# A change to a kernel

A Trainium2 kernel in raw Bass. Each change is traced through the code before it is run; then its result is given, and at the end why.

## The inputs

From the reference program:

~~~python
D_MODEL = 1024
BATCH = 1
SEQ = 512
DEPTH = 2
DEC_BATCH = 8
DEC_SEQ = 8
PAST_LEN = 256
PAGE_SIZE = 128
SSD_HEADS = 6
SSD_HEAD_DIM = 64
SSD_INNER = SSD_HEADS * SSD_HEAD_DIM
SSD_GROUPS = 2
SSD_STATE = 128
SSD_CONV = 4
SSD_CONV_DIM = SSD_INNER + 2 * SSD_GROUPS * SSD_STATE
SSD_CHUNK = 64
GLA_HEADS = 4
GLA_HEAD_K = 32
GLA_HEAD_V = 64
GLA_DK = GLA_HEADS * GLA_HEAD_K
GLA_DV = GLA_HEADS * GLA_HEAD_V
GLA_GATE_RANK = 16
GLA_TAU = 16.0
GLA_CHUNK = 16
ATT_HEADS = 6
ATT_HEAD_DIM = 64
ATT_DIM = ATT_HEADS * ATT_HEAD_DIM
DILATION_PATTERNS = ((128, 1), (512, 4), (2048, 16))
ATT_MAX_WINDOW = 2048
ATT_KEYS = DILATION_PATTERNS[0][0] // DILATION_PATTERNS[0][1] + 1
ATT_Q_BLOCK = 64
D_MIX = SSD_INNER + GLA_DV + ATT_DIM
IN_SPLITS = (SSD_INNER, SSD_CONV_DIM, SSD_HEADS,
             GLA_DK, GLA_DK, GLA_DV, GLA_DV, GLA_GATE_RANK,
             ATT_DIM, ATT_DIM, ATT_DIM)
D_IN_PROJ = sum(IN_SPLITS)
D_FF = ((8 * D_MODEL // 3 + 127) // 128) * 128
~~~

The reference program's inputs, by name, type and shape:

~~~text
x_prompt: float32 [1, 512, 1024]
x_sample: float32 [8, 8, 1024]
c_prompt: float32 [1, 1024]
c_sample: float32 [8, 1024]
state_ssd: float32 [2, 8, 6, 64, 128]
state_ssd_conv: float32 [2, 8, 3, 896]
state_gla: float32 [2, 8, 4, 32, 64]
cache_attn_k: float32 [2, 8, 256, 6, 64]
cache_attn_v: float32 [2, 8, 256, 6, 64]
w_in: float32 [2, 1024, 3222]
w_out: float32 [2, 1024, 1024]
ssd_conv_w: float32 [2, 4, 896]
ssd_conv_b: float32 [2, 896]
ssd_dt_bias: float32 [2, 6]
ssd_a_log: float32 [2, 6]
ssd_d: float32 [2, 6]
ssd_norm_w: float32 [2, 384]
gla_w_gate: float32 [2, 16, 128]
gla_b_gate: float32 [2, 128]
gla_norm_w: float32 [2, 64]
norm_w: float32 [2, 3, 1024]
w_mod: float32 [2, 1024, 9216]
b_mod: float32 [2, 9216]
ffn1_w_in: float32 [2, 1024, 5632]
ffn1_w_out: float32 [2, 2816, 1024]
ffn2_w_in: float32 [2, 1024, 5632]
ffn2_w_out: float32 [2, 2816, 1024]
norm_f: float32 [1024]
~~~

## The kernel

This version passes the check below. Parts that the changes do not touch are left out, as marked.

~~~python
import math
from contextlib import ExitStack
import concourse.bass as bass
from concourse import mybir
F32 = mybir.dt.float32
F32R = mybir.dt.float32r
I32 = mybir.dt.int32
ALU = mybir.AluOpType
ACT = mybir.ActivationFunctionType
AX = mybir.AxisListType
D = 1024
DEPTH = 2
SEQ = 512
NB, NI = 8, 8
TS = NB * NI
T = SEQ + TS
HALF = T // 2
P = 128
# ... lines 19 to 32 left out
AH, AD = 6, 64
AI = AH * AD
NJ = AH * AD // P
NCH = SEQ // P
NTT = NCH + 1
NEG = -1e30
splits = (SI, CT * P, SH, GH * GK, GH * GK, GDV, GDV, RANK, AI, AI, AI)
# ... lines 40 to 64 left out
def projection_groups():
    out = []
    for u, (kind, c0, width) in enumerate(IN_UNITS):
        nth = sum(1 for k, _, _ in IN_UNITS[:u] if k == kind)
        if kind in ("av", "gv"):
            out += [(u, kind, "token", t, nth) for t in range(NTT)]
# ... lines 71 to 88 left out
def program(nc, A, O):
    ctx = ExitStack()
    with ctx:
# ... lines 92 to 98 left out
        def sem(name):
            if name not in stage_sems:
                stage_sems[name] = stage_ctx.enter_context(nc.semaphore(name))
            return stage_sems[name]
# ... lines 103 to 123 left out
        tri8 = sb("tri8", [TS, TS])
# ... lines 125 to 130 left out
        PS = ctx.enter_context(nc.psum_tensor("PS", [P, 8, 512], F32))
        MASKS = (("levm", 8 * P), ("nwin", SEQ), ("ndec", PAST + TS), ("rmask", T), ("hmask", GDV), ("bd64", P), ("gts", P),
                 ("tri", P))
# ... lines 134 to 140 left out
        nwin, ndec, rmask, hmask, bd64, gts, tri = [mask(n) for n, _ in MASKS[1:]]
# ... lines 142 to 174 left out
        IN_W = DT * T + (CT * (T + CONV - 1) + CT * NB * (NI + CONV - 1) + CT * (CONV - 1 + NB * (CONV - 1))) \
            + 2 * T + NJ * T + NTT * AI + T + NTT * GDV + 2 * (DT * T + P - TS)
# ... lines 177 to 198 left out
        def unit_kind(n):
# ... lines 200 to 205 left out
            half, r = divmod(m, HF + DT)
# ... lines 207 to 217 left out
        def load_unit(e, n, i=0):
# ... lines 219 to 223 left out
            dst = slot_view(wslot, n).rearrange("p (k n) -> p k n", n=w)
            if kind[0] == "up":
                v = dram_rows(A[f"ffn{kind[1]}_w_in"], l).rearrange("p k (g n) -> p k g n", g=2)
                for g in range(2):
                    e.dma_start(dst[:, g * DT:(g + 1) * DT], v[:, :, g, bass.ds((kind[2] * HF + kind[3] + 2 * i) * P, P)])\
# ... lines 229 to 233 left out
            elif kind[0] == "in" and IN_UNITS[kind[1]][0] == "lr":
                for a, b, c0 in ((0, DT_AT, O_LR), (DT_AT, w, O_DT)):
                    e.dma_start(dst[:, :, a:b], dram_rows(A["w_in"], l)[:, :, c0:c0 + b - a]).then_inc(w_ready[n % 2], 16)
# ... lines 237 to 241 left out
            for a, b in ((0, cut), (cut, k)):
                e.dma_start(dst[:, a:b], v[:, k0 + a:k0 + b, bass.ds(c0, w)]).then_inc(w_ready[n % 2], 16)
# ... lines 244 to 288 left out
        def load_mod(e, l, dst, t, k0, k1):
            return e.dma_start(dst, dram_rows(A["w_mod"], l)[:, k0:k1, bass.ds(t * P, MW)])
# ... lines 291 to 351 left out
        with ExitStack() as st:
            N_SETUP_MODS = 2 * DT // MODC + 1
            xin, wm, xsq, cin, nfr, prow = scoped(
                st, "setup", [(NTT, D), (4, DT * MW), (DT, T), (1, D), (1, P), (2 * DEPTH, P)])
            own(st, "opening_weights", [P, X_BASE + 3 * XW + 2 * SLOT - NTT * D - 4 * DT * MW - DT * T - D - P - 2 * DEPTH * P])
# ... lines 357 to 383 left out
            def _(e):
# ... lines 385 to 397 left out
                link(e.affine_select(out=tri[:], in_=ones[:], compare_op=ALU.is_ge, fill=0.0,
# ... lines 399 to 412 left out
            def _(e):
# ... lines 414 to 418 left out
                for lay in range(DEPTH):
                    rows, crow = prow[:, 2 * lay, :], prow[:, 2 * lay + 1, :]
                    def load(dst, src):
                        e.dma_start(dst, src).then_inc(sem("params_loaded"), 16)
# ... lines 423 to 446 left out
            def _(e):
# ... lines 448 to 453 left out
                e.wait_ge(s_in, 16 * NTT)
# ... lines 455 to 494 left out
            def _(e):
# ... lines 496 to 513 left out
                for k in range(7):
# ... lines 515 to 517 left out
                    link(e.tensor_tensor(levm[:, 1 + k, :], t0, tri[:], ALU.mult))
                link(e.tensor_tensor(levm[:, 1, :], levm[:, 1, :], ident[:], ALU.add))
                link(e.tensor_scalar(t0, xf, float(NI), None, ALU.is_lt))
                link(e.tensor_tensor(tri8[:], tri[0:TS, 0:TS], t0[0:TS, 0:TS], ALU.mult))
# ... lines 522 to 641 left out
        def tail_dve(e, q, m, banks, first_done, second_done, opening, before=lambda: None):
# ... lines 643 to 674 left out
        def ffn_block(l, q, k, m_gate, n0, next_units, pending):
# ... lines 676 to 678 left out
            if True:
# ... lines 680 to 757 left out
                with nc.Block(no_gpsimd_drain=True) as block:
# ... lines 759 to 946 left out
                    def _(e):
# ... lines 948 to 961 left out
                        def copy(g, m, dst, bank, done):
# ... lines 963 to 965 left out
                            e.activation(dst, PS[:, bank, 0:HALF], ACT.Copy).then_inc(snap, 1)
# ... lines 967 to 1332 left out
        for l in range(DEPTH):
# ... lines 1334 to 1348 left out
            (dt_x, dt_abs, dt_pos, dt_one, dt_ln, dt_eq, dt_, a_) = [tiny[:, i, 0:NTT * SH] for i in range(8)]
            bias6, alog6, dcol, te = tiny[:, 8, 0:SH], tiny[:, 9, 0:SH], tiny[:, 10, 0:NJ], tiny[:, 11, 0:SH]
            dec, decN, d6 = tiny[:, 11, 8:8 + 2 * SH], tiny[:, 12, 0:NJ * NB], tiny[:, 13, 0:SH]
# ... lines 1352 to 1355 left out
            akT, av = scoped(att_in, "att_in", [(NJ, T), (NTT, AI)])
            gla_in2 = gla_in.enter_context(ExitStack())
            glr, gv = scoped(gla_in2, "gla_in", [(1, T), (NTT, GDV)])
# ... lines 1359 to 1391 left out
            W, kEt, wg = carve(mix_t, [(GH, SEQ), (NTT, P), (1, P)])
# ... lines 1393 to 1417 left out
            group_of_tile = {g[4] - NJ: n for n, g in enumerate(groups) if g[1] == "zx"}
            ATT_FROM = last_group[max(u for u, x in enumerate(IN_UNITS) if x[0] in ("aqk", "av"))] + 1
            CONV_ORDER = [g[4] - NJ for g in groups if g[1] == "zx" and g[4] >= NJ]
            CIN_AT = 6
            def conv_of(s):
                i, odd = divmod(s - CIN_AT - 2, 2)
# ... lines 1424 to 1427 left out
            def group_at(s):
                n, part = divmod(s - DENSE_LAG, 2)
                return (ATT_FROM + n, part) if n >= 0 and ATT_FROM + n < NG else (None, 0)
            with nc.Block(no_gpsimd_drain=True) as block:
                @block.sync
                def _(e):
                    for dst, name in ((bias6, "ssd_dt_bias"), (alog6, "ssd_a_log"), (d6, "ssd_d")):
                        e.dma_start(dst, A[name][bass.ds(l, 1)].to_broadcast([P, SH])).then_inc(sem("ssd_params"), 16)
# ... lines 1436 to 1441 left out
                    for n in range(u_in + 2, u_out + 2):
                        if n == u_in + 4:
                            clear_retired(e)
                        if n == u_in + 11:
# ... lines 1446 to 1455 left out
                            for t in range(NTT):
                                for m in range(ATT_FROM - 2 * NTT + t, ATT_FROM, NTT):
                                    e.wait_ge(kept_by[m], kept_no[m])
                                if t < NCH:
                                    dst = O["v_p"][bass.ds(l, 1), 0, t * P:(t + 1) * P].rearrange("a t h d -> (a t) (h d)")
                                else:
                                    dst = O["v_s"][bass.ds(l, 1)].rearrange("a b i h d -> (a b i) (h d)")
                                e.dma_start(dst, av[0:P if t < NCH else TS, t, :]).then_inc(sem("v_stored"), 16)
                        load_unit(e, n)
                    e.wait_ge(sem("gla_stored"), 16 * 2 * GH)
                    e.wait_ge(sem("v_stored"), 16 * NTT)
# ... lines 1467 to 1477 left out
                def _(e):
# ... lines 1479 to 1498 left out
                    def gate_in():
# ... lines 1500 to 1506 left out
                        for c in range(NTT):
                            nt = P if c < NCH else TS
                            ins = e.matmul(PS[0:nt, 6, c * SH:(c + 1) * SH], glr[DT_AT:DT_AT + SH, c * P:c * P + nt],
# ... lines 1510 to 1564 left out
                    def gla_sample_out():
# ... lines 1566 to 1572 left out
                        for h in range(GH):
                            p2, h2 = divmod(h, 2)
# ... lines 1575 to 1599 left out
                    def scores(u):
                        h, i = divmod(u, NCH)
# ... lines 1602 to 1614 left out
                    def values(u):
                        h, i = divmod(u, NCH)
# ... lines 1617 to 1680 left out
                def keep(e, n, on_scalar):
# ... lines 1682 to 1684 left out
                    def move(dst, src, f=None, scale=1.0):
                        if on_scalar:
                            return e.activation(dst, src, ACT.Copy if f is None else f, scale=scale)
                        if scale != 1.0:
                            return e.tensor_scalar(dst, src, scale, None, ALU.mult)
                        return e.tensor_copy(dst, src)
                    nt = P if c < NCH else TS
                    if kind == "aqk":
                        ins = move(halves((aqT if m < NJ else akT)[:, m % NJ, :]), bank2(b))
# ... lines 1694 to 1703 left out
                    elif kind in ("av", "gv"):
                        width = IN_UNITS[u][2]
                        dst = av[0:nt, c, m * width:(m + 1) * width] if kind == "av" else gv[0:nt, c, :]
                        ins = move(dst, PS[0:nt, b, 0:width])
# ... lines 1708 to 1718 left out
                def _(e):
# ... lines 1720 to 1739 left out
                    def o_copy(u):
                        h, i = divmod(u, NCH)
# ... lines 1742 to 1824 left out
                def _(e):
# ... lines 1826 to 1906 left out
                    def dt_out():
# ... lines 1908 to 1920 left out
                        e.scalar_tensor_tensor(out=by_head(a_), in0=by_head(dt_), scalar=-1.0, in1=bc(alog6, 1, NTT),
# ... lines 1922 to 2082 left out
                        if s in (1, 4):
                            gla_norm(s // 4)
                        if s == CIN_AT:
                            e.wait_ge(sem("gla_stored"), 16 * 2 * GH)
                            e.wait_ge(sem("cin_turned"), 1)
                            e.tensor_copy(Us[:, :, :, 0:CONV - 1],
                                          PS[:, 7, 0:CT * NC3].rearrange("p (c b r) -> p c b r", c=CT, b=NB))\
                                .then_inc(sem("cin_kept"), 1)
                        if conv_of(s) is not None:
                            taps(conv_of(s))
            scope.close()
            gla_in2.close()
            end_stage()
            scope = ExitStack()
            ring, qbd, KT, Sd, PTd, ktok, rows = scoped(
                scope, "dec", [(4, 2, AI), (NJ, 2, P), (2, NJ, PAST), (NJ, PAST + TS), (NJ, 3 * P), (2, AI), (1, CT * P)])
            (h0T, xdt, Bt, Gm, E_, EC, cbm, xdE, xdEs, ST, Btm, aexp, yb) = scoped(
                scope, "ssd", [(2, SI), (2, SI), (2, SG * SN), (2, SH * P), (2, SH, P), (2, SH, P), (SG, P),
# ... lines 2101 to 2106 stand in the diff
            dec_scores, new_scores = PSf[:, 0:NJ * PAST], PSf[:, NJ * PAST:NJ * (PAST + TS)]
            ring_loaded = [sem(f"ring_loaded{i}") for i in range(4)]
            ORD = [0, 1, 2, NCH, 3]
            NP_ = len(ORD)
            NK = 2 * NP_
            KEYS_AT = [(0, 1), (2, 3), (4, 5), (6, 7)]
            NKB = len(KEYS_AT)
            VALUES_AT = {NK - 3: (0, 1), NK - 2: (2, 3, 4), NK - 1: (5, 6, 7)}
            NEW_BANKS = (2, 3, 0)
            ssd_stored = sem("ssd_stored")
            def prompts_before(p):
                return sum(1 for c in ORD[:p] if c < NCH)
            def tok(c):
                return (slice(c * P, (c + 1) * P), P) if c < NCH else (slice(SEQ, T), TS)
            with nc.Block(no_gpsimd_drain=True) as block:
                @block.sync
                def _(e):
                    def cache(name, b):
                        return A[name][bass.ds(l, 1), b].rearrange("a (s p) h d -> p (a s) (h d)", p=P)
                    for b in range(4):
                        e.dma_start(ring[:, b], cache("cache_attn_k", b)).then_inc(ring_loaded[b], 16)
                    clear_retired(e)
                    for t in range(NTT):
                        e.wait_ge(sem("ktok_kept"), t + 1)
                        if t < NCH:
# ... lines 2132 to 2138 stand in the diff
                    e.dma_start(O["conv_s"][bass.ds(l, 1)].rearrange("a b r n -> (a b r) n"),
                                rows[CONV - 1:NTAIL, :]).then_inc(sem("rows_stored"), 16)
# ... lines 2141 to 2146 stand in the diff
                    for b in range(NB):
                        if b < 4:
                            e.wait_ge(sem("ky_turned"), b + 5)
                        else:
                            e.wait_ge(sem("v_used"), b - 3)
                        e.dma_start(ring[:, b % 4], cache("cache_attn_v", b)).then_inc(ring_loaded[b % 4], 16)
                    for b in range(NB):
                        e.wait_ge(sem("ssd_new"), b + 1)
                        e.dma_start(O["ssd_s"][bass.ds(l, 1), b].rearrange("a (j t) p n -> (t p) (a j) n", t=2),
                                    h0n[:, b]).then_inc(ssd_stored, 16)
# ... lines 2157 to 2164 stand in the diff
                    e.memset(qbd[:], 0.0).then_inc(sem("qbd_zero"), 1)
                    e.memset(ST[:, 0, :], 0.0).then_inc(sem("ssd_zero"), 1)
                @block.tensor
                def _(e):
                    def turn_x(p):
                        c = ORD[p]
                        s, n = tok(c)
                        if p >= 2:
                            e.wait_ge(sem("ssd_state"), 2 * prompts_before(p - 1))
                        for j in range(NJ):
                            ins = e.transpose(PS[0:n, 7, j * P:(j + 1) * P], xc[:, j, s], ident[:])
                        ins.then_inc(sem("x_turned"), 1)
                    def segments(k):
                        p, g = divmod(k, 2)
                        c = ORD[p]
                        s, n = tok(c)
                        gt = gts[:] if c < NCH else gt8[:]
                        gm = Gm[:, p % 2, :].rearrange("p (h t) -> p h t", t=P)[0:n, g * R3:(g + 1) * R3, 0:n]
                        e.wait_ge(sem("gm_ready"), p + 1)
                        if k >= 1:
                            e.wait_ge(sem("ssd_exps"), k)
                            e.wait_ge(sem("cbm_ready"), k)
                        if g == 1 and p >= 1:
                            e.wait_ge(sem("y_kept"), p)
                        e.matmul(PS[0:n, 4, 0:R3 * n], gt, gm, start=True, stop=True)
                        e.matmul(PS[0:n, 6, R3 * P:R3 * P + n], xc[:, 3 + g, s], xc[:, 5 + g, s], start=True, stop=True)
                        e.matmul(PS[:, 5, 0:R3 * n], ones[0:n, :], gm, start=True, stop=True)
                        if c == NCH and g == 0:
                            e.matmul(PS[0:n, 5, 200:200 + SH], gt, a_[0:n, NCH * SH:NTT * SH], start=True, stop=True)
                            e.wait_ge(sem("aexp_ready"), 1)
                            for j in range(NJ):
                                e.matmul(PS[:, 5, 208 + j * NB:208 + (j + 1) * NB],
                                         aexp[0:TS, 2 * j:2 * j + 2, :].rearrange("p a b -> p (a b)"), bsel[:],
                                         start=True, stop=True)
                        e.transpose(PS[0:n, 5, R3 * P:R3 * P + P], xc[:, 3 + g, s], ident[:]).then_inc(sem("seg_done"), 1)
                    def outputs(p):
                        c = ORD[p]
                        s, n = tok(c)
                        e.wait_ge(sem("xdt_ready"), p + 1)
                        e.wait_ge(sem("ssd_parts"), 2 * p + 2)
                        if p >= 1:
                            e.wait_ge(sem("y_kept"), p)
                        if 1 <= c < NCH:
                            e.wait_ge(sem("ssd_state"), 2 * c)
                        if c == 0:
                            e.wait_ge(sem("ssd_zero"), 1)
                        for h in range(SH):
                            j, h2 = divmod(h, 2)
                            o = PS[h2 * 64:(h2 + 1) * 64, 6, j * n:(j + 1) * n]
                            e.matmul(o, xdt[0:n, p % 2, h * SP_:(h + 1) * SP_], E_[0:n, p % 2, h, 0:n],
                                     start=(c < NCH or j == 0), stop=False, skip_group_check=True)
                            if c < NCH:
                                ins = e.matmul(o, ST[:, c % 2, h * SP_:(h + 1) * SP_], EC[:, p % 2, h, :], start=False,
                                               stop=True, skip_group_check=True)
                        if c < NCH:
                            ins.then_inc(sem("y_done"), 1)
                    def local(p):
                        if p + 1 < NP_:
                            e.wait_ge(sem("xdt_ready"), p + 2)
                        for g in range(SG):
                            ins = e.matmul(PS[:, 7, g * R3 * SP_:(g + 1) * R3 * SP_], Bt[:, p % 2, g * SN:(g + 1) * SN],
                                           xdE[:, g * R3 * SP_:(g + 1) * R3 * SP_], start=True, stop=True)
                        ins.then_inc(sem("ssd_local"), 1)
                    def turn_h0(b):
                        if b == 0:
                            e.wait_ge(sem("dec_pt_kept"), NJ)
                            e.wait_ge(sem("h0_loaded"), 16 * NB)
                        if b >= 2:
                            e.wait_ge(sem("h0T_kept"), b - 1)
                        for j in range(NJ):
                            ins = e.transpose(PS[:, 2 + b % 2, j * P:(j + 1) * P], h0n[:, b, j, :], ident[:])
                        ins.then_inc(sem("h0_turned"), 1)
                    def old_state_out(p, b):
                        e.wait_ge(sem("h0T_kept"), b + 1)
                        for h in range(SH):
                            j, h2 = divmod(h, 2)
# ... lines 2241 to 2245 left out
                    def new_states(half):
                        if half == 0:
                            e.wait_ge(sem("batches_ready"), 1)
                            e.wait_ge(sem("dec_pt_kept"), NJ)
# ... lines 2250 to 2253 left out
                        for h in range(SH):
                            j, h2 = divmod(h, 2)
                            g = h // R3
# ... lines 2257 to 2260 left out
                    def turn_ktok(t):
                        nt = P if t < NCH else TS
                        if t >= 2:
                            e.wait_ge(sem("ktok_kept"), t - 1)
                        for j in range(NJ):
                            ins = e.transpose(PS[0:nt, t % 2, j * P:(j + 1) * P], akT[:, j, t * P:t * P + nt], ident[:])
# ... lines 2267 to 2287 left out
                    def scores(b):
                        if b == 0:
                            e.wait_ge(sem("ktok_kept"), NTT)
# ... lines 2291 to 2293 left out
                        for j in range(NJ):
# ... lines 2295 to 2297 left out
                    def scores_of_new():
                        for j in range(NJ):
# ... lines 2300 to 2303 left out
                    def turn_p(j):
                        e.wait_ge(sem("dec_p_ready"), j + 1)
                        e.transpose(PS[:, j, 0:P], Sd[:, j, 0:P], ident[:])
                        e.transpose(PS[:, j, P:2 * P], Sd[:, j, P:2 * P], ident[:])
                        e.transpose(PS[0:TS, j, 2 * P:3 * P], Sd[:, j, PAST:PAST + TS], ident[:])\
                            .then_inc(sem("dec_pt_turned"), 1)
                    def values_of_new():
                        e.wait_ge(sem("dec_pt_kept"), NJ)
                        for j in range(NJ):
                            e.matmul(PS[:, 1, j * P:(j + 1) * P], av[0:TS, NCH, j * P:(j + 1) * P],
                                     PTd[0:TS, j, 2 * P:3 * P], start=(j == 0), stop=False, skip_group_check=True)
                    def values(b):
                        e.wait_ge(ring_loaded[b % 4], 16 * (2 + b // 4 + 1))
                        for j in range(NJ):
                            for s in range(2):
                                at = j * P + b * 16
                                ins = e.matmul(PS[:, 1, at:at + 16], ring[:, b % 4, s, j * P:(j + 1) * P],
                                               PTd[:, j, s * P + b * 16:s * P + (b + 1) * 16], start=False,
                                               stop=(b == NB - 1 and s == 1), skip_group_check=True)
                        ins.then_inc(sem("v_used"), 1)
                    turn_x(0)
                    segments(0)
                    for t in range(NTT):
                        turn_ktok(t)
                        if t == 1:
# ... lines 2329 to 2359 stand in the diff
                                local(p)
                            else:
                                for b in range(NB):
                                    if 2 <= b + 1 < NB:
                                        turn_h0(b + 1)
                                    old_state_out(p, b)
                    def y_sums(h):
                        for g in range(SG):
                            ins = e.matmul(PS[:, 4 + 2 * h + g, 0:HALF], ones[:], halves(xc[:, 2 * g, :])[:, h, :],
                                           start=True, stop=True)
                        ins.then_inc(sem("y_sumsq"), 1)
                    e.wait_ge(sem("ssd_exps"), NK)
                    e.wait_ge(sem("y_summed"), 3)
                    y_sums(0)
                    new_states(1)
                    e.wait_ge(sem("ssd_state"), 2 * NCH)
                    e.wait_ge(sem("dec_o_kept"), 2)
                    for j in range(NJ):
                        ins = e.transpose(PS[:, 1, j * P:(j + 1) * P], ST[:, NCH % 2, j * P:(j + 1) * P], ident[:])
                    ins.then_inc(sem("st_turned"), 1)
                    e.wait_ge(sem("y_summed"), NP_)
                    e.wait_ge(sem("y_kept"), NP_)
                    y_sums(1)
                @block.scalar
                def _(e):
                    def exps(k):
                        p, g = divmod(k, 2)
                        c = ORD[p]
                        _, n = tok(c)
                        hs = slice(g * R3, (g + 1) * R3)
                        e.wait_ge(sem("seg_done"), k + 1)
# ... lines 2391 to 2393 left out
                        e.activation(E_[0:n, p % 2, hs, 0:n], PS[0:n, 4, 0:R3 * n].rearrange("p (h t) -> p h t", t=n), ACT.Exp)
                        e.activation(EC[:, p % 2, hs, 0:n], PS[:, 5, 0:R3 * n].rearrange("p (h t) -> p h t", t=n), ACT.Exp)
                        if c == NCH and g == 0:
                            e.activation(te[0:n, :], PS[0:n, 5, 200:200 + SH], ACT.Exp)
                            e.activation(decN, PS[:, 5, 208:208 + NJ * NB], ACT.Exp)
                        e.activation(Bt[0:n, p % 2, g * SN:(g + 1) * SN], PS[0:n, 5, R3 * P:R3 * P + P], ACT.Copy)\
# ... lines 2400 to 2412 left out
                        e.activation(h0T[:, b % 2, :], PS[:, 2 + b % 2, 0:SI], ACT.Copy).then_inc(sem("h0T_kept"), 1)
                    def squares(p):
                        s, n = tok(ORD[p])
                        e.wait_ge(sem("y_gated"), p + 1)
                        e.activation(xc[:, 0:NJ, s], zT[:, :, s], ACT.Square).then_inc(sem("y_squares"), 1)
                    e.preload_act_table(ACT.Exp)
                    for k in range(NK):
                        p, g = divmod(k, 2)
                        exps(k)
                        if k == 0:
                            e.wait_ge(sem("rows_turned"), 1)
                            e.activation(rows[0:NTAIL, 0:512], PS[0:NTAIL, 2, :], ACT.Copy).then_inc(sem("rows_kept"), 1)
                            e.activation(rows[0:NTAIL, 512:CT * P], PS[0:NTAIL, 3, 0:CT * P - 512], ACT.Copy)\
                                .then_inc(sem("rows_kept"), 1)
                        for b in KEYS_AT[k] if k < NKB else ():
                            keep_keys(b)
                        if g == 1 and p >= 1:
                            squares(p - 1)
# ... lines 2431 to 2437 stand in the diff
                                             accum_out=rsumd[:, j:j + 1]).then_inc(sem("dec_exps"), 1)
                    e.preload_act_table(ACT.Sqrt)
                    def y_root(h):
                        e.wait_ge(sem("y_sumsq"), h + 1)
                        for g in range(SG):
                            e.activation(halves(xc[:, 3 + g, :])[:, h, :], PS[:, 4 + 2 * h + g, 0:HALF], ACT.Sqrt,
                                         scale=float(SG) / SI, bias=epsc[:])
                    e.wait_ge(sem("v_used"), NB)
                    for h2 in range(2):
                        r = slice(h2 * AD, (h2 + 1) * AD)
                        e.activation(aqT[r, :, SEQ:T].rearrange("p j (b i) -> p j b i", i=NI),
                                     PS[r, 1, 0:SI].rearrange("p (j b i) -> p j b i", j=NJ, i=16)
# ... lines 2450 to 2457 stand in the diff
                    for kt in READY:
                        e.wait_ge(sem("dec_o_kept"), 2)
                        e.activation(mix_tile(0, kt), mix[:, kt, :], ACT.Copy).then_inc(sem("mix_hi"), 1)
                    e.wait_ge(sem("st_turned"), 1)
                    e.activation(stT[:], PS[:, 1, 0:SI].rearrange("p (j n) -> p j n", n=P), ACT.Copy)\
                        .then_inc(sem("stT_kept"), 1)
                    y_root(1)
                @block.vector
                def _(e):
                    link = Link(e, "dec_step")
                    def heads(x):
                        return x.rearrange("p (h q) -> p h q", q=SP_)
                    def steps(p):
                        c = ORD[p]
                        _, n = tok(c)
                        if p >= 2:
                            e.wait_ge(sem("seg_done"), 2 * (p - 1))
                        e.tensor_tensor(Gm[:, p % 2, :].rearrange("p (h t) -> p h t", t=P)[0:n, :, 0:n],
                                        bc(tri[:] if c < NCH else tri8[:], 1, SH),
                                        bc(a_[0:n, c * SH:(c + 1) * SH], 2, n), ALU.mult).then_inc(sem("gm_ready"), 1)
                    def times_dt(p):
                        c = ORD[p]
                        _, n = tok(c)
                        e.wait_ge(sem("x_turned"), p + 1)
                        if p >= 2:
# ... lines 2483 to 2497 stand in the diff
                            e.wait_ge(sem("ssd_local"), prompts_before(p))
                        end = E_[0:n, p % 2, hs, P - 1:P].to_broadcast([n, R3, SP_]) if c < NCH else bc(te[0:n, hs], 2, SP_)
                        e.tensor_tensor(heads((xdE if c < NCH else xdEs)[0:n, half]), heads(xdt[0:n, p % 2, half]), end,
                                        ALU.mult).then_inc(sem("ends_used"), 1)
                        if c < NCH:
                            at = (p % 2) * SH + g * R3
                            e.tensor_copy(dec[:, at:at + R3].unsqueeze(2), EC[:, p % 2, hs, P - 1:P])\
                                .then_inc(sem("decay_kept"), 1)
                        e.wait_ge(sem("cbm_ready"), k + 1)
                        e.wait_ge(sem("ends_used"), k + 1)
                        e.tensor_tensor(E_[0:n, p % 2, hs, 0:n], E_[0:n, p % 2, hs, 0:n], bc(cbm[0:n, g, 0:n], 1, R3), ALU.mult)
                        if c < NCH:
                            e.wait_ge(sem("decay_kept"), 2 * prompts_before(p) + g + 1)
                        e.tensor_tensor(EC[:, p % 2, hs, 0:n], EC[:, p % 2, hs, 0:n], bc(xc[:, 5 + g, s], 1, R3), ALU.mult)\
                            .then_inc(sem("ssd_parts"), 1)
                    def state(p):
                        c = ORD[p]
                        old, new = ST[:, c % 2, :], ST[:, (c + 1) % 2, :]
                        if c == 0:
                            e.wait_ge(sem("ssd_zero"), 1)
                        else:
                            e.wait_ge(sem("y_done"), ORD.index(c - 1) + 1)
                        e.wait_ge(sem("ssd_parts"), 2 * p + 2)
# ... lines 2521 to 2526 left out
                    def gated(p):
                        s, n = tok(ORD[p])
                        e.wait_ge(sem("y_done"), p + 1)
                        at = (p % 2) * NJ
                        for j in range(NJ):
# ... lines 2532 to 2535 left out
                        e.tensor_tensor(zT[:, :, s], yb[:, at:at + NJ, 0:n], zT[:, :, s], ALU.mult).then_inc(sem("y_gated"), 1)
                    def sum_squares_of(p):
                        s, n = tok(ORD[p])
                        e.wait_ge(sem("y_squares"), p + 1)
                        for t, a, z in ((0, 0, 64), (2, 64, P)):
                            ins = e.tensor_tensor(xc[a:z, t, s], xc[a:z, t, s], xc[a:z, 1, s], ALU.add)
                        ins.then_inc(sem("y_summed"), 1)
                    def new_state(b):
                        half, q = divmod(b, NB // 2)
                        e.wait_ge(sem("ssd_new_local"), half + 1)
                        for j in range(NJ):
                            ins = e.scalar_tensor_tensor(out=h0n[:, b, j, :], in0=h0n[:, b, j, :],
                                                         scalar=decN[:, j * NB + b:j * NB + b + 1],
                                                         in1=PS[:, NEW_BANKS[j], q * P:(q + 1) * P], op0=ALU.mult, op1=ALU.add)
                        ins.then_inc(sem("ssd_new"), 1)
                    steps(0)
                    times_dt(0)
                    e.wait_ge(sem("qbd_zero"), 1)
                    for h2 in range(2):
                        for m in range(2):
                            r = slice(h2 * AD, (h2 + 1) * AD)
                            dst = qbd[r, :, m, :].rearrange("p j (g q i) -> p j g q i", q=4, i=NI)[:, :, :, 2 * m + h2, :]
                            src = aqT[r, :, SEQ:T].rearrange("p j (g q i) -> p j g q i", q=2, i=NI)[:, :, :, m, :]
                            e.tensor_copy(dst, src).then_inc(sem("qbd_ready"), 1)
# ... lines 2560 to 2574 stand in the diff
                                                   in1=grT[:, p2, :], op0=ALU.mult, op1=ALU.mult)
                        if k == NK - 3:
# ... lines 2577 to 2590 stand in the diff
                                e.tensor_scalar(Sd[:, j, :], Sd[:, j, :], rsumd[:, j:j + 1], None, ALU.mult)\
                                    .then_inc(sem("dec_p_ready"), 1)
                            for j in range(NJ):
                                e.wait_ge(sem("dec_pt_turned"), j + 1)
# ... lines 2595 to 2601 stand in the diff
                                new_state(b)
                        if g == 1:
                            if ORD[p] < NCH:
                                state(p)
# ... lines 2606 to 2619 stand in the diff
            end_stage()
            ORDER = READY + [0, 1, 2]
            with nc.Block(no_gpsimd_drain=True) as block:
                @block.sync
                def _(e):
                    for n in range(u_out + 2, u_ffn2 + 2):
                        load_unit(e, n)
                    e.wait_ge(ssd_stored, 16 * (NB + 1))
                    clear_retired(e)
                @block.tensor
                def _(e):
                    def out_weights(n):
                        return [x[n % 2].rearrange("p (k n) -> p k n", k=DT) for x in out_w]
                    def mix_parts(kt):
                        return [(halves(mix_tile(0, kt))[:, h, :], halves(mix_tile(1, kt))[:, h, :]) for h in range(2)]
                    def part(d, kts):
                        n = u_out + d // 2
                        e.wait_ge(w_split, n + 1)
# ... lines 2638 to 2717 left out
        with ExitStack() as st:
            hf, yt = scoped(st, "final", [(DT, T), (NTT, D)])
            with nc.Block() as block:
                q = "out_"
                @block.scalar
                def _(e):
                    second_root(e, q)
                    for t in range(NTT):
# ... lines 2726 to 2730 left out
                def _(e):
                    second_sums(e, q)
                    for t in range(NTT):
# ... lines 2734 to 2745 left out
                def _(e):
# ... lines 2747 to 2761 left out
                    for t in range(2, NTT):
                        keep_y(t)
                @block.sync
                def _(e):
                    clear_retired(e)
                    for t in range(NTT):
# ... lines 2768 to 2774 left out
                    e.wait_ge(sem("y_stored"), 16 * NTT)
# ... lines 2776 to 2801 left out
~~~

## The check

Each version is built for the chip and then run in the instruction-level simulator with its race detector on. The run must end, and the outputs must be finite and agree with the reference within bounds. A version can fail by a data race, a semaphore race, a deadlock, NaN or inf, wrong values, a read of memory that it has not written, or a refusal by the build. The simulator fills memory that was never written with NaN and refuses most reads of bytes that still belong to an earlier tile.

## Change 1, to the kernel above

~~~diff
--- before.py
+++ after.py
@@ -2101,6 +2101,8 @@
                                (1, SI), (1, SI), (2, SI), (NB // 2, SG * SN), (SH, SP_), (2 * NJ, P)])
             h0n, stT = scoped(scope, "ssd_out", [(NB, NJ, P), (NJ, P)])
             rows, xdE, xdEs = rows[:, 0, :], xdE[:, 0, :], xdEs[:, 0, :]
+            def key_rows(t):
+                return ktok[:, t, :] if t < 2 else h0n[:, t - 2].rearrange("p j n -> p (j n)")
             nmaxd, rsumd = small[:, 2 * NU:2 * NU + NJ], small[:, 2 * NU + NJ:2 * NU + 2 * NJ]
             R3 = SH // SG
             PSf = PS.rearrange("p b n -> p (b n)")
@@ -2132,7 +2134,7 @@
                             dst = O["k_p"][bass.ds(l, 1), 0, t * P:(t + 1) * P].rearrange("a t h d -> (a t) (h d)")
                         else:
                             dst = O["k_s"][bass.ds(l, 1)].rearrange("a b i h d -> (a b i) (h d)")
-                        e.dma_start(dst, ktok[0:P if t < NCH else TS, t % 2, :]).then_inc(sem(f"k_stored{t % 2}"), 16)
+                        e.dma_start(dst, key_rows(t)[0:P if t < NCH else TS]).then_inc(sem("k_stored"), 16)
                     e.wait_ge(sem("rows_kept"), 2)
                     e.dma_start(O["conv_p"][bass.ds(l, 1), 0].rearrange("a r n -> (a r) n"),
                                 rows[0:CONV - 1, :]).then_inc(sem("rows_stored"), 16)
@@ -2141,6 +2143,7 @@
                     for b in range(4, NB):
                         e.wait_ge(sem("ky_turned"), b - 3)
                         e.dma_start(ring[:, b % 4], cache("cache_attn_k", b)).then_inc(ring_loaded[b % 4], 16)
+                    e.wait_ge(sem("k_stored"), 16 * NTT)
                     for b in range(NB):
                         e.dma_start(h0n[:, b], A["state_ssd"][bass.ds(l, 1), b]
                                     .rearrange("a (j t) p n -> (t p) (a j) n", t=2)).then_inc(sem("h0_loaded"), 16)
@@ -2157,8 +2160,6 @@
                     e.wait_ge(sem("stT_kept"), 1)
                     e.dma_start(O["ssd_p"][bass.ds(l, 1), 0].rearrange("a (j t) p n -> (t p) (a j) n", t=2), stT[:])\
                         .then_inc(ssd_stored, 16)
-                    e.wait_ge(sem("k_stored0"), 16 * 3)
-                    e.wait_ge(sem("k_stored1"), 16 * 2)
                     e.wait_ge(sem("rows_stored"), 32)
                 @block.gpsimd
                 def _(e):
@@ -2329,31 +2330,36 @@
                             turn_tails()
                     for k in range(NK):
                         p, g = divmod(k, 2)
-                        if g == 1 and k + 1 < NK:
+                        if k == NKB + 1:
                             segments(k + 1)
-                        if k == NKB + 1:
-                            for j in range(NJ):
-                                turn_p(j)
                         for b in KEYS_AT[k] if k < NKB else ():
                             turn_keys(b)
                             if b >= 1:
                                 scores(b - 1)
+                            if g == 1 and b == KEYS_AT[k][0]:
+                                segments(k + 1)
                         if k == NKB:
                             scores(NB - 1)
                             scores_of_new()
-                        if k == NKB + 2:
-                            turn_h0(0)
-                            turn_h0(1)
                         if k == NK - 3:
                             values_of_new()
                         for b in VALUES_AT.get(k, ()):
                             values(b)
+                            if k == NK - 3 and b == 0:
+                                segments(k + 1)
                         if k == NK - 2:
                             new_states(0)
+                        if k == NKB + 2:
+                            segments(k + 1)
                         if g == 0 and p + 1 < NP_:
                             turn_x(p + 1)
-                        if g == 0:
+                        if g == 0 and k != NKB + 2:
                             segments(k + 1)
+                        if k == NKB + 2:
+                            for j in range(NJ):
+                                turn_p(j)
+                            turn_h0(0)
+                            turn_h0(1)
                         if g == 1:
                             outputs(p)
                             if ORD[p] < NCH:
@@ -2431,7 +2437,7 @@
                         if k == NK - 3:
                             for b in range(NB):
                                 keep_h0(b)
-                        if k == NKB + 1:
+                        if k == NKB + 2:
                             for j in range(NJ):
                                 e.wait_ge(sem("dec_neg_max"), 1)
                                 e.activation(Sd[:, j, :], Sd[:, j, :], ACT.Exp, scale=-1.0, bias=nmaxd[:, j:j + 1],
@@ -2450,8 +2456,7 @@
                                      [:, :, :, h2 * NI:(h2 + 1) * NI], ACT.Copy).then_inc(sem("dec_o_kept"), 1)
                     squares(NP_ - 1)
                     y_root(0)
-                    for t in range(2):
-                        e.wait_ge(sem(f"k_stored{t}"), 16 * (3 - t))
+                    e.wait_ge(sem("k_stored"), 16 * NTT)
                     e.wait_ge(sem("rows_stored"), 32)
                     e.wait_ge(sem("y_done"), NP_)
                     out_hi(e, u_out)
@@ -2483,15 +2488,21 @@
                             e.wait_ge(sem("y_done"), p - 1)
                         e.tensor_tensor(heads(xdt[0:n, p % 2, :]), heads(PS[0:n, 7, 0:SI]),
                                         bc(dt_[0:n, c * SH:(c + 1) * SH], 2, SP_), ALU.mult).then_inc(sem("xdt_ready"), 1)
+                    def causal(k):
+                        p, g = divmod(k, 2)
+                        c = ORD[p]
+                        _, n = tok(c)
+                        e.wait_ge(sem("seg_done"), k + 1)
+                        if k >= 2:
+                            e.wait_ge(sem("ssd_parts"), k - 1)
+                        e.tensor_tensor(cbm[0:n, g, 0:n], PS[0:n, 6, R3 * P:R3 * P + n],
+                                        tri[:] if c < NCH else tri8[:], ALU.mult).then_inc(sem("cbm_ready"), 1)
                     def parts(k):
                         p, g = divmod(k, 2)
                         c = ORD[p]
                         s, n = tok(c)
                         hs = slice(g * R3, (g + 1) * R3)
                         half = slice(g * R3 * SP_, (g + 1) * R3 * SP_)
-                        e.wait_ge(sem("seg_done"), k + 1)
-                        e.tensor_tensor(cbm[0:n, g, 0:n], PS[0:n, 6, R3 * P:R3 * P + n],
-                                        tri[:] if c < NCH else tri8[:], ALU.mult).then_inc(sem("cbm_ready"), 1)
                         e.wait_ge(sem("ssd_exps"), k + 1)
                         e.wait_ge(sem("xdt_ready"), p + 1)
                         if c < NCH and p >= 1:
@@ -2560,15 +2571,17 @@
                     for t in range(NTT):
                         nt = P if t < NCH else TS
                         e.wait_ge(sem("ktok_turned"), t + 1)
-                        if t >= 2:
-                            e.wait_ge(sem(f"k_stored{t % 2}"), 16 * (t // 2))
-                        e.tensor_copy(ktok[0:nt, t % 2, :], PS[0:nt, t % 2, 0:AI]).then_inc(sem("ktok_kept"), 1)
+                        e.tensor_copy(key_rows(t)[0:nt], PS[0:nt, t % 2, 0:AI]).then_inc(sem("ktok_kept"), 1)
                     e.tensor_copy(aexp[0:TS], bc(a_[0:TS, NCH * SH:NTT * SH], 2, SP_)).then_inc(sem("aexp_ready"), 1)
                     for k in range(NK):
                         p, g = divmod(k, 2)
-                        if g == 0 and p + 1 < NP_:
+                        if g == 0 and p + 1 < NP_ and k != NKB + 2:
                             steps(p + 1)
+                        if k not in (NKB + 1, NKB + 2):
+                            causal(k)
                         parts(k)
+                        if k == NKB + 2:
+                            steps(p + 1)
                         if k in (1, 3):
                             p2 = k // 2
                             e.scalar_tensor_tensor(out=grT[:, p2, :], in0=oT[:, p2, :], scalar=cols[:, R_GNORM:R_GNORM + 1],
@@ -2577,14 +2590,18 @@
                             e.tensor_tensor(Btm[0:TS], bc(Bt[0:TS, p % 2, :], 1, NB // 2), bc(batch4, 2, SG * SN), ALU.mult)\
                                 .then_inc(sem("batches_ready"), 1)
                         if k == NKB:
+                            times_dt(p + 1)
+                            causal(k + 1)
                             e.wait_ge(sem("dec_scored"), 1)
                             for a, z, src in ((0, PAST, dec_scores), (PAST, PAST + TS, new_scores)):
                                 e.scalar_tensor_tensor(out=Sd[:, :, a:z], in0=src.rearrange("p (j s) -> p j s", j=NJ),
                                                        scalar=-scale, in1=bc(ndec[:, a:z], 1, NJ), op0=ALU.mult, op1=ALU.add)\
                                     .then_inc(sem("dec_neg"), 1)
+                        if k == NKB + 1:
+                            causal(k + 1)
                             e.wait_ge(sem("dec_neg"), 2)
                             e.tensor_reduce(nmaxd, Sd[:], AX.X, ALU.min).then_inc(sem("dec_neg_max"), 1)
-                        if k == NKB + 1:
+                        if k == NKB + 2:
                             e.wait_ge(sem("dec_exps"), NJ)
                             link(e.reciprocal(rsumd, rsumd))
                             for j in range(NJ):
@@ -2595,7 +2612,7 @@
                                 e.tensor_copy(PTd[:, j, 0:PAST], PS[:, j, 0:PAST])
                                 e.tensor_copy(PTd[0:TS, j, PAST:PAST + P], PS[0:TS, j, PAST:PAST + P])\
                                     .then_inc(sem("dec_pt_kept"), 1)
-                        if g == 0 and p + 1 < NP_:
+                        if g == 0 and p + 1 < NP_ and k != NKB:
                             times_dt(p + 1)
                         if k == NK - 2:
                             for b in range(NB // 2):
@@ -2606,14 +2623,15 @@
                             gated(p)
                             if p >= 1:
                                 sum_squares_of(p - 1)
-                    for b in range(NB // 2, NB):
+                    sum_squares_of(NP_ - 1)
+                    for b in range(NB // 2, NB // 2 + 2):
                         new_state(b)
-                        if b == NB // 2:
-                            sum_squares_of(NP_ - 1)
                     out_lo(e, u_out)
                     for n, kt in enumerate(READY[:2]):
                         e.wait_ge(sem("mix_hi"), n + 1)
                         e.tensor_tensor(mix_tile(1, kt), mix[:, kt, :], mix_tile(0, kt).bitcast(F32), ALU.subtract)
+                    for b in range(NB // 2 + 2, NB):
+                        new_state(b)
             scope.close()
             att_in.close()
             gla_in.close()
~~~

### Trace

1. The hunks, in order.
 - `key_rows(t)`: `ktok` slot t for t<2, otherwise `h0n[:, t-2]` as a flat row.
 - Sync: key stores read `key_rows(t)`; one `k_stored` replaces `k_stored0/1`; a wait for 16*NTT is put before the `h0n` loads; the two tail waits go.
 - Tensor: `segments(k+1)` is moved within odd k and at k=6; `turn_p` and `turn_h0(0/1)` are moved after `turn_x(4)` at k=6.
 - Scalar: the decode Exp moves from k=5 to k=6; the tail waits on `k_stored`.
 - Vector: `causal(k)` is split out of `parts(k)` with an `ssd_parts` wait (`cbm`, bank 6); the `ktok` copies lose their wait; `steps`, `times_dt`, `causal` and the softmax blocks move; the last `new_state` calls are reordered.

2. Constants: NCH=4, NTT=5, NJ=3, NB=8, NP_=5, NK=10, NKB=4, ORD=[0,1,2,4,3], R3=3, so R3*P=384.

3. Key rows. Is `h0n` read before it is written, or overwritten early? `h0n[:, t-2]` is NJ*P=384 wide, equal to AI=384. Tiles 2, 3, 4 use `h0n` slots 0, 1, 2. Vector writes partitions 0:nt and increments `ktok_kept`; sync waits for t+1 and stores 0:P or 0:TS, the same partitions. State loads into `h0n` come after `e.wait_ge(sem("k_stored"), 16 * NTT)` = 80, the full sum of five DMAs, so no partial count can satisfy it. `ktok` slots are written once each, so the dropped wait is not needed. Both operands are SBUF or a PSUM source on Vector, which is legal. That wait also covers the removed tail waits. Closed.

4. Are all segments issued once? `segments(0)` precedes the loop. k=0→1, k=1→2 (after turn_keys(2)), k=2→3, k=3→4, k=4→5, k=5→6 (`k == NKB + 1`), k=6→7 (`k == NKB + 2`, the g==0 line being skipped), k=7→8 after values(0), k=8→9. Complete. For `causal`: 0 to 4 in place, 5 at k=4, 6 at k=5, 7, 8, 9 in place; the skip tuple is (5, 6). For `steps`: 1, 2, 3 at k=0, 2, 4; 4 at k=6 after parts(6). For `times_dt`: 1, 2, then 3 at k=4 early, 4 at k=6. Complete.

5. Is there a cycle at k=4..6? Tensor k=4: scores, then turn_x(3) (ssd_state 4, from state(1) at k=3), segments(5). Vector k=4: times_dt(3) needs x_turned 4 and y_done 2, both available; causal(5) needs seg_done 6 and ssd_parts 4; then `dec_scored`. Tensor k=5: segments(6) needs gm_ready 4 (steps(3), vector k=4), ssd_exps 6 and cbm_ready 6 (causal(5)). outputs(2) needs ssd_parts 6; local(2) needs xdt_ready 4, already given. Vector k=5: parts(5), causal(6) (seg_done 7), nmaxd, state(2), gated(2). Scalar k=6: exps(6), then the decode Exp on `dec_neg_max`. No cycle in the printed lines; lines 2391-2393 of `exps` are left out.

6. k=6, 7. Tensor k=6: segments(7) needs cbm_ready 7 (causal(6)), ssd_exps 7 and y_kept 3 (gated(2)); turn_x(4) needs ssd_state 6; turn_p needs dec_p_ready, which vector k=6 gives after parts(6), steps(4) and dec_exps 3. turn_h0(0) needs dec_pt_kept 3 from the same vector block. times_dt(4) needs x_turned 5, issued before turn_p. Tensor k=7: segments(8) needs gm_ready 5, ssd_exps 8 (exps(7) before `keep_h0`) and cbm_ready 8 (causal(7), vector k=7). Nothing closes a loop.

7. `Gm` and `cbm` reuse. steps(4) writes Gm slot 0 after seg_done 6, i.e. after segments(5), its last reader. causal(6) writes cbm half 0 after ssd_parts 5, i.e. after parts(4), its last reader. causal(5) writes half 1 after ssd_parts 4. The `cbm` reuse is closed by `e.wait_ge(sem("ssd_parts"), k - 1)`, the `Gm` reuse by the `seg_done` wait in `steps`.

8. Bank 6 is shared: `segments` puts the B·C product at columns 384 up, and `outputs` puts y at columns 0:384 of the same bank. Can an early `causal` read it while `outputs` writes it? Before the change, causal(2p+2) sat in parts(2p+2), after gated(p), which waits `y_done` p+1; so outputs(p) had ended. Middle trip, unchanged: causal(4) at vector k=4 follows gated(1) at k=3, so outputs(1) is over.

9. causal(5), moved: the next Tensor write to bank 6 after segments(5) is segments(6), which waits cbm_ready 6, i.e. causal(5) itself. outputs(1) precedes segments(5), whose seg_done is waited on. Ordered.

10. causal(6), moved to k=5. Vector order: parts(5) (ssd_parts becomes 6), causal(6), then the reduce, then state(2) and gated(2). causal(6) waits seg_done 7 and ssd_parts 5, then reads `PS[0:64, 6, 384:448]`. Tensor order at k=5: segments(6), then outputs(2). outputs(2) waits xdt_ready 3, ssd_parts 6, y_kept 2 and ssd_state 4. None of these follows causal(6): ssd_parts 6 is raised by parts(5), just before it, and y_kept 2 is from k=3. outputs(2) then writes `PS[h2*64:(h2+1)*64, 6, j*n:(j+1)*n]`, with n=128 on partitions 0-127.

11. Does anything order them the other way? causal(6) does not wait y_done 3; that wait is in gated(2), later. So a Tensor write and a Vector read of bank 6, quadrants 0 and 1, are unordered. The columns are disjoint, but the Trainium skill's PSUM page says two engines in one bank and quadrant at once collide even at disjoint columns, and that guarding must be by bank. The printed code guards this elsewhere: `if g == 1 and p >= 1: e.wait_ge(sem("y_kept"), p)` in `segments` keeps columns 384 up from being written while gated reads 0:384.

12. Is the overlap likely in time? Both become free on almost the same event: parts(5)'s last operation raises ssd_parts to 6 and releases outputs(2), while Vector goes on at once to causal(6). segments(6) was issued earlier, needing only exps(5) and causal(5). The overlap is the expected case.

13. Remaining places. causal(7) follows k=6 on Vector; outputs(3) waits ssd_parts 8, given after causal(7). causal(8) follows gated(3), as before. segments(8) between values(0) and values(1) writes banks 4, 5, 6, while values accumulate in bank 1, so no `start` clears their bits. The tail: sum_squares_of(4) now precedes new_state(4); its y_squares 5 comes from scalar, which needs y_gated 5 only. new_state(6) and (7) after out_lo read banks 2, 3, 0; mix_hi comes from scalar before it waits `st_turned`, so no cycle shows, though out_lo and out_hi are left out.

14. Weighing. Counts, slots and semaphore totals hold, and no deadlock appears. One fault stands: causal(6) on Vector against outputs(2) on Tensor in PSUM bank 6, with no semaphore between them. The data would be intact at disjoint columns, so the remaining doubt is whether the check applies the rule by bank. The forecast is a PSUM bank conflict reported as a data race in the first layer.

Verdict before the run: it fails with a data race (chance of passing: 25 in 100).

### Result

The version failed with a data race.

~~~text
PsumBankConflict: PSUM bank conflict (core 0): DVE READ(PS) and the earlier PE WRITE(PS) both use PSUM bank 6, partitions 0-31, and nothing orders them: the earlier instruction is PE instruction #5194 and engine DVE is only synchronized with PE instructions through #5184.
Prior Instruction I-8080 :  PE Matmult out=[dt.float32@PS_set+3328:[[4096, 64], [1, 128]]] in=[dt.float32@ssd_0_set+5632:[[10624, 128], [1, 128]], dt.float32@ssd_0_set+7936:[[10624, 128], [1, 64]]] start_tensor_calc=False stop_tensor_calc=True tile_size=(128, 64) tile_position=(0, 0) 
Current Instruction I-8637 : DVE TensorTensor wait:S[ssd_parts]>=5 out=[dt.float32@ssd_0_set+6656:[[10624, 64], [1, 64]]] in=[dt.float32@PS_set+3456:[[4096, 64], [1, 64]], dt.float32@tri8_set:[[64, 64], [1, 64]]] op=AluOpType.mult  update:S[cbm_ready]++1
~~~

## Trying a fix

Steps 10 and 11 found it. PE I-8080 writes `PS_set+3328`, which is bank 6, columns 256 to 383, in `outputs(2)`; DVE I-8637 reads column 384 with `tri8` and `ssd_parts` at 5, which is `causal(6)`. A repair can hold `outputs(2)` until `cbm_ready` reaches 7; that read needs only `segments(6)`, already issued.

~~~diff
--- before.py
+++ after.py
@@ -2362,4 +2362,6 @@
                             turn_h0(1)
                         if g == 1:
+                            if k == NKB + 1:
+                                e.wait_ge(sem("cbm_ready"), k + 2)
                             outputs(p)
                             if ORD[p] < NCH:
~~~

At k=5 the new wait asks for `cbm_ready` 7, raised by `causal(6)` itself, so its bank 6 read ends before `outputs(2)` writes. `causal(6)` needs `seg_done` 7 and `ssd_parts` 5, neither of which follows `outputs(2)`, so no cycle arises. The eighth increment needs `segments(7)`, issued after this wait. The other early call, `causal(5)`, is already ordered. What remains is a second fault in left-out lines that the first one hid. Chance of passing: 85 in 100.

The patched version passed the check.

The run confirms that the patched order passes the check, races and deadlock included; it was not run on a chip. The patch cures the fault and gives up only the overlap of `outputs(2)` with `causal(6)`. No other printed place needs the same wait. The cause's "needs only `segments(6)`" is false: `causal(6)` also waits for `ssd_parts` 5, as the forecast says.

## Why change 1 failed

The rule is by bank: two engines may not use one PSUM bank and 32-partition quadrant unordered, whatever the columns. It comes from the Trainium skill's PSUM page, and the message applies it.

Before the change, the `y_done` wait in `gated(2)` came before this multiply in Vector's order, and so put it after `outputs(2)`.

On a chip, overlapping accesses would raise `PSUM_COLLISION`, and the page reports mostly wrong data for colliding readers.

The trace in hindsight. The forecast of the change was right, for the right cause; steps 10 and 11 decided it.

Step 12, "needing only exps(5) and causal(5)", is false: `segments(6)` also waits for `gm_ready` 4, from `steps(3)`, and for `aexp_ready` 1. Its "expected case" is a guess about timing that no run measured.

Step 13, "needs y_gated 5 only", is false: Scalar first passes `e.wait_ge(sem("v_used"), NB)`, that is 8.

Step 14, "The data would be intact at disjoint columns", is false: the PSUM page reports mostly wrong reads there too.

The message settles step 14's doubt: the check works by bank and partition group. The run of the patched version finds no deadlock in the moved order. Step 5 rested partly on left-out lines of `exps`, and step 13 on the unseen `out_lo` and `out_hi`.

To carry over. When a PSUM access is moved past a wait on another engine's completion, list every access by the other engines to the same bank and quadrant, reads and other columns included, and find the semaphore wait that orders each one, directly or through a chain.
